# A change to a kernel

A Trainium2 kernel in Tile. Each change is traced through the code before it is run; then its result is given, and at the end why.

## The inputs

From the reference program:

~~~python
D_MODEL = 1024
BATCH = 1
SEQ = 256
DEPTH = 2
HEAD_DIM = 64
EPS = 1e-6
SWA_Q_HEADS = 8
SWA_KV_HEADS = 2
SWA_GROUP = SWA_Q_HEADS // SWA_KV_HEADS
WINDOW = 128
BLOCK = 128
SWA_WIDTH = SWA_Q_HEADS * HEAD_DIM
KV_WIDTH = SWA_KV_HEADS * HEAD_DIM
SSM_WIDTH = D_MODEL // 2
SSM_GROUP_CH = 16
SSM_GROUPS = SSM_WIDTH // SSM_GROUP_CH
SSM_STATE = 64
DT_MIN = 0.001
DT_MAX = 0.1
EVEN_IN = SWA_WIDTH + 2 * KV_WIDTH + SSM_WIDTH
EVEN_MIX = SWA_WIDTH + SSM_WIDTH
SB_HEADS = D_MODEL // HEAD_DIM
SB_WIDTH = SB_HEADS * HEAD_DIM
SB_BLOCK = 128
D_FF = -(-8 * D_MODEL // (3 * 256)) * 256
N_EVEN = (DEPTH + 1) // 2
N_ODD = DEPTH // 2
DEPTH_2 = 1
M_HEADS = 4
M_HEAD_DIM = 128
M_WIDTH = M_HEADS * M_HEAD_DIM
CONV_W = 4
CHUNK = 128
A_HEADS = 8
A_HEAD_DIM = 64
A_WIDTH = A_HEADS * A_HEAD_DIM
DIL_PATTERNS = ((128, 1), (512, 4), (2048, 16))
N_BUCKETS = 32
MAX_DISTANCE = 2048
MIX_WIDTH = M_WIDTH + A_WIDTH
IN_COLS = 3 * M_WIDTH + 2 * M_HEADS + 3 * A_WIDTH
PEER_HEADS = 8
def setup_inputs(seed=0):
    out = dict(first_inputs(seed))
    for name, value in second_inputs(seed + 1).items():
        if name != "x":
            out[name + "_2"] = value
    return out
def setup_inputs(seed=0):
    import zlib
    import numpy as np
    out = dict(_drawn_inputs(seed))
    spreads = {}
    factors = {'even_norm': 7.186,
     'q_norm': 8.0,
     'k_norm': 8.0,
     'sinks': 4.777,
     'ssm_a_re': 8.0,
     'ssm_b_re': 3.072,
     'ssm_b_im': 3.118,
     'ssm_c_re': 3.052,
     'ssm_c_im': 3.043,
     'ssm_b_glu': 8.0,
     'odd_norm': 4.078,
     'norm1_g_2': 4.67,
     'conv_b_2': 6.433,
     'ig_b_2': 200.0,
     'mh_norm_g_2': 8.0,
     'skip_m_2': 8.0,
     'qn_g_2': 8.0,
     'kn_g_2': 8.0,
     'norm2_g_2': 8.0,
     'w_query_2': 5.814,
     'sub_keys1_2': 5.986,
     'sub_keys2_2': 5.9,
     'expert_u_2': 6.449,
     'expert_v_2': 5.792}
    for name, (base, spread) in spreads.items():
        noise = np.random.default_rng([zlib.crc32(name.encode()), seed]).standard_normal(out[name].shape)
        drawn = base * np.exp(spread * noise) if base else spread * noise
        out[name] = __import__('jax').numpy.asarray(drawn.astype(out[name].dtype))
    for name, factor in factors.items():
        out[name] = (out[name] * factor).astype(out[name].dtype)
    return out
~~~

## The kernel

This version passes the check below. Parts that the changes do not touch are left out, as marked.

~~~python
import math
from contextlib import ExitStack
import numpy as np
import concourse.bass as bass
import concourse.tile as tile
from concourse import mybir
from concourse._compat import with_exitstack
F32 = mybir.dt.float32
F32R = mybir.dt.float32r
BF16 = mybir.dt.bfloat16
I32 = mybir.dt.int32
U32 = mybir.dt.uint32
AF = mybir.ActivationFunctionType
OP = mybir.AluOpType
AX = mybir.AxisListType
PSUM = bass.MemoryType.PSUM
DRAM = bass.MemoryType.DRAM
NEG = -1.0e30
# ... lines 19 to 26 left out
CC = {}
# ... lines 28 to 30 left out
    CC[_n] = (_o, _o + _w)
# ... lines 32 to 40 left out
LC = 4
# ... lines 42 to 45 left out
def tile_kernel(ctx: ExitStack, tc: tile.TileContext, x, w, eu, ev, pp, cst, rows, ifb, wif, bias, wqk, subk, out, stage=99, dbg=None):
# ... lines 47 to 49 left out
    V = nc.vector
    G = nc.gpsimd
    T = nc.tensor
    S = nc.sync
    def act(o, i, f, **k):
        return A.activation(o, i, f, **k)
    def cp(o, i):
        return A.activation(o, i, AF.Copy)
    def tt(o, a, b, op, e=None):
        return (e or V).tensor_tensor(o, a, b, op=op)
    def mul(o, a, b, e=None):
        return tt(o, a, b, OP.mult, e)
    def add(o, a, b, e=None):
        return tt(o, a, b, OP.add, e)
    def sub(o, a, b, e=None):
        return tt(o, a, b, OP.subtract, e)
    def ts(o, a, s1, s2, op0, op1=None, e=None):
        if op1 is None:
            return (e or V).tensor_scalar(o, a, s1, None, op0=op0)
        return (e or V).tensor_scalar(o, a, s1, s2, op0=op0, op1=op1)
    def stt(o, a, s, b, op0, op1, **k):
        return V.scalar_tensor_tensor(o, a, s, b, op0=op0, op1=op1, **k)
    consts = ctx.enter_context(tc.tile_pool(name="consts", bufs=1))
    acts = ctx.enter_context(tc.tile_pool(name="acts", bufs=1))
    ring = ctx.enter_context(tc.tile_pool(name="ring", bufs=1))
    dram = ctx.enter_context(tc.tile_pool(name="dram", bufs=1, space=DRAM))
    psum = ctx.enter_context(tc.tile_pool(name="psum", bufs=1, space=PSUM))
    def bank(name="mm", bufs=4):
        return psum.tile([128, 512], F32, name=name, tag=name, bufs=bufs)
    class Stream:
# ... lines 80 to 87 left out
        def load(self):
            r = self.pool.tile([128, 1024], F32, name="raw", tag="raw", bufs=self.nraw)
            S.dma_start(r, self.ap[self.i])
# ... lines 91 to 93 left out
            cp(hi, r)
            self.last = sub(lo, r, hi.bitcast(F32))
            return hi, lo
    def split(hi, lo, src, eng_hi="a"):
        if eng_hi == "a":
            cp(hi, src)
        else:
            V.tensor_copy(hi, src)
        sub(lo, src, hi.bitcast(F32))
# ... lines 103 to 105 left out
    wk = p1.enter_context(tc.tile_pool(name="wk", bufs=1))
# ... lines 107 to 110 left out
    S.dma_start(ppa, pp[:, 0:48])
    S.dma_start(xt[0], x[0:128, :])
    S.dma_start(c2[:, 0:128], cst[:, 0:128])
    S.dma_start(xt[1], x[128:256, :])
    S.dma_start(gcol, pp[:, PP["gain"][0]:PP["gain"][1]])
    def C(n):
        a, b = CC[n]
        return c2[:, a:b]
    def load_c(n, pool, np_=128, **k):
        a, b = CC[n]
        t = pool.tile([np_, b - a], F32, name="c_" + n, **k)
        S.dma_start(t, cst[:np_, a:b])
        return t
    ident = C("ident")
# ... lines 125 to 130 left out
    bfp = lambda n: bfc[:, n * 128:(n + 1) * 128]
    bfc = wk.tile([128, 384], BF16, name="bfc")
    swab = wk.tile([128, 256], BF16, name="swab")
    ones = wk.tile([128, 128], F32, name="ones")
    ifb_t = wk.tile([4, 2], F32, name="ifb_t")
    def late_consts():
        S.dma_start(c2[:, 128:256], cst[:, 128:256])
        S.dma_start(ifb_t, ifb)
        V.tensor_copy(bfp(0), C("ident"))
        for n_, k_ in ((1, "mstrict"), (2, "mincl")):
            V.tensor_copy(bfp(n_), load_c(k_, wk, tag="ctmp", bufs=1))
        V.tensor_copy(swab, load_c("swa", wk, tag="ctmp", bufs=1))
    def rsqrt(y, v, n, nm, pool=wk, e=G):
        u = pool.tile([128, n], F32, name=nm + "u", tag="rs_u%d" % n, bufs=2)
        ts(y.bitcast(I32), v.bitcast(I32), -0.5, float(0x5F3759DF), OP.mult, OP.add, e)
        for _ in range(3):
            mul(u, y, y, e)
            mul(u, u, v, e)
            ts(u, u, -0.5, 1.5, OP.mult, OP.add, e)
            mul(y, y, u, e)
        return y
    def transpose4(srcs, tag="mm"):
        p = bank(tag)
        for i, s_ in enumerate(srcs):
            T.transpose(p[:, i * 128:(i + 1) * 128], s_, ident)
        return p
    def prep(gain, acc=None):
        gi = GAINS.index(gain)
        ss = wk.tile([128, 4], F32, name="nss", tag="nss", bufs=2)
        pb = [bank() for _ in range(4)]
        for j in range(2):
            for hf in range(2):
                c = slice(hf * 512, (hf + 1) * 512)
                if acc is not None:
                    add(xt[j][:, c], xt[j][:, c], acc[j][hf])
                for k in range(4 * hf, 4 * hf + 4):
                    T.transpose(pb[k // 2][:, (k % 2) * 256 + j * 128:(k % 2) * 256 + (j + 1) * 128],
                                xt[j][:, k * 128:(k + 1) * 128], ident)
        for k in range(8):
            p = pb[k // 2][:, (k % 2) * 256:(k % 2 + 1) * 256]
            gk = gcol[:, gi, k:k + 1]
            act(xh[:, k], p, AF.Copy, scale=gk)
        for k in range(8):
            p = pb[k // 2][:, (k % 2) * 256:(k % 2 + 1) * 256]
            stt(xl[:, k], p, gcol[:, gi, k:k + 1], xh[:, k].bitcast(F32), OP.mult, OP.subtract)
        for j in range(2):
            for hf in range(2):
                sq = wk.tile([128, 512], F32, name="nsq", tag="nsq", bufs=1)
                act(sq, xt[j][:, hf * 512:(hf + 1) * 512], AF.Square, accum_out=ss[:, 2 * j + hf:2 * j + hf + 1])
        v = wk.tile([128, 2], F32, name="nv", tag="nv", bufs=2)
        s3 = ss.rearrange("p (j h) -> p j h", h=2)
        add(v, s3[:, :, 0], s3[:, :, 1], G)
        ts(v, v, 1.0 / 1024, EPS, OP.mult, OP.add, e=G)
# ... lines 184 to 187 left out
    def rows_of(r):
        dg = wk.tile([128, 2, 128], F32, name="ndg", tag="ndg", bufs=1)
        for j in range(2):
            last_dg[0] = ts(dg[:, j], ident, r[:, j:j + 1], None, OP.mult, e=G)
        p = bank()
        T.matmul(p[:, 0:256], ones, dg.rearrange("p j t -> p (j t)"), start=True, stop=True)
        rb = wk.tile([128, 256], F32, name="nrb", tag="nrb", bufs=1)
        cp(rb, p[:, 0:256])
        return rb
    def mm_ws(p, hi, lo, off, kn, rh, rl, stride=128):
        seq = ((hi, rh), (lo, rh), (hi, rl))
        for a, (l, r) in enumerate(seq):
# ... lines 200 to 203 left out
        T.matmul(p, xhi, hi, start=first, stop=False)
        T.matmul(p, xlo, hi, start=False, stop=False)
        T.matmul(p, xhi, lo, start=False, stop=last)
    def xs_block(n=512, tag="mm"):
        ps = [bank(tag), bank(tag)]
        per = 1024 // n
        for u in range(8 // per):
            hi, lo = W.next()
            for kk in range(per):
                k = u * per + kk
                for j in range(2):
                    sl = slice(j * 128, (j + 1) * 128)
# ... lines 216 to 218 left out
    def out_accum():
        return [[bank("acc", 4) for _ in range(2)] for _ in range(2)]
    def out_chunk(acc, oh, ol, first, last):
        out_chunks(acc, [(oh, ol)], first, last)
    def out_chunks(acc, os, first, last):
        ws = [W.next() for _ in os]
        for j in range(2):
            sl = slice(j * 128, (j + 1) * 128)
            for i, (oh, ol) in enumerate(os):
                hi, lo = ws[i]
                for hf in range(2):
                    c = slice(hf * 512, (hf + 1) * 512)
                    mm_xs(acc[j][hf], oh[:, sl], ol[:, sl], hi[:, c], lo[:, c], first and i == 0, last and i == len(os) - 1)
    def dump(n, ap):
        if n in dbg:
            S.dma_start(dbg[n], ap)
    def even_layer(_):
        es = ExitStack()
        sb = es.enter_context(tc.tile_pool(name="sb", bufs=1))
# ... lines 238 to 244 stand in the diff
        for i in range(2):
# ... lines 246 to 251 stand in the diff
        dt, ar, ai = t16("dt"), t16("ar"), t16("ai")
        def exp_f32(o, x_):
            ni = st.tile([128, 16], I32, name="eni", tag="eni")
            nf, r_, q_ = (st.tile([128, 16], F32, name=n_, tag=n_) for n_ in ("enf", "er", "eq"))
            sc_ = st.tile([128, 16], I32, name="esc", tag="esc")
            ts(r_, x_, -87.0, 87.0, OP.max, OP.min)
            ts(ni, r_, 1.0 / math.log(2.0), None, OP.mult)
            V.tensor_copy(nf, ni)
            stt(r_, nf, -0.693359375, r_, OP.mult, OP.add)
            stt(r_, nf, 0.693359375 - math.log(2.0), r_, OP.mult, OP.add)
            ts(sc_, nf, 8388608.0, 127.0 * 8388608.0, OP.mult, OP.add)
            ts(q_, r_, 1.0 / math.factorial(9), None, OP.mult)
            for i_ in range(8, 0, -1):
                stt(q_, q_, 1.0 / math.factorial(i_), r_, OP.add, OP.mult)
            stt(o, q_, 1.0, sc_.bitcast(F32), OP.add, OP.mult)
# ... lines 267 to 272 left out
        kf, rr, tmp = t16("kf"), t16("rr"), t16("tmp")
        ts(ki, ai, 1.0 / (2 * math.pi), None, OP.mult)
# ... lines 275 to 277 left out
        stt(rr, kf, -C1, ai, OP.mult, OP.add)
        stt(rr, kf, -C2, rr, OP.mult, OP.add)
        stt(rr, kf, -C3, rr, OP.mult, OP.add)
        ts(tmp, rr, math.pi, -2 * math.pi, OP.is_gt, OP.mult)
        add(rr, rr, tmp)
        ts(tmp, rr, -math.pi, 2 * math.pi, OP.is_lt, OP.mult)
        add(rr, rr, tmp)
        ts(rr, rr, 3.1415925, -3.1415925, OP.min, OP.max)
        sn, sh, cs = t16("sn"), t16("sh"), t16("cs")
        act(sn, rr, AF.Sin)
        act(sh, rr, AF.Sin, scale=0.5)
        mul(sh, sh, sh)
        ts(cs, sh, -2.0, 1.0, OP.mult, OP.add)
        def cmul(orr, oii, ar_, ai_, br_, bi_, shape, e=None):
            n_ = int(np.prod(shape[1:]))
            if e is G:
                b_ = st.tile([128, 4, 512], F32, name="cmG", tag="cmG")
# ... lines 295 to 297 left out
            if len(shape) == 3:
                t = [t_.rearrange("p (s q) -> p s q", s=shape[1]) for t_ in t]
# ... lines 300 to 308 left out
        pr = st.tile([128, 16, LC + 1], F32, name="pr")
        pi = st.tile([128, 16, LC + 1], F32, name="pi")
        G.memset(pr[:, :, 0:1], 1.0)
        G.memset(pi[:, :, 0:1], 0.0)
        mul(pr[:, :, 1], mag, cs)
        mul(pi[:, :, 1], mag, sn)
        for n in (1, 2):
            b3 = lambda t: t[:, :, n:n + 1].to_broadcast([128, 16, n])
            cmul(pr[:, :, n + 1:2 * n + 1], pi[:, :, n + 1:2 * n + 1], pr[:, :, 1:n + 1], pi[:, :, 1:n + 1],
                 b3(pr), b3(pi), [128, 16, n])
        lm1, den, wr, wi, t0, t1 = (t16(n) for n in ("lm1", "den", "wr", "wi", "t0", "t1"))
        lre, lim = pr[:, :, 1], pi[:, :, 1]
        ts(lm1, lre, -1.0, None, OP.add)
        mul(t0, a_re, a_re)
        mul(t1, a_im, a_im)
        add(den, t0, t1)
        V.reciprocal(den, den)
# ... lines 326 to 328 left out
        mul(wr, t0, den)
# ... lines 330 to 333 left out
        mul(wi, t2, den)
        W.prefetch()
        r = prep("even_norm")
        uP = sb.tile([128, 4, LC, 64], F32, name="uP")
        tc_ = lambda t: t.rearrange("p (c t) -> p t c", t=LC)
        pu = []
        for m in range(4):
            hi, lo = W.next()
            p = bank()
            mm_ws(p[:, :256], hi, lo, 0, 8, xh, xl)
            pu.append(p)
            if m == 0:
                continue
            if m == 1:
                rb = rows_of(r)
            for i in ((0, 1) if m == 1 else (m,)):
                mul(uP[:, i], tc_(pu[i][:, :256]), tc_(rb))
# ... lines 351 to 357 stand in the diff
        uds = ud.rearrange("(s q) t -> q s t", q=32)
        for d_ in range(LC):
            (S if d_ % 2 else A).dma_start(u4[d_ * 32:(d_ + 1) * 32, :, d_:LC].rearrange("q s t c -> q s (t c)"),
                                           uds[:, :, 0:256 - 64 * d_])
        with tc.issue_after(last_dg[0].ins):
            ec = sb.tile([128, 16, 64], F32, name="ec")
            es_ = sb.tile([128, 16, 64], F32, name="es")
            zr, zi = cs, sn
            for n in range(2):
                nr, ni = t16("zr%d" % n), t16("zi%d" % n)
                cmul(nr, ni, zr, zi, zr, zi, [128, 16], G)
                zr, zi = nr, ni
            G.memset(ec[:, :, 0:1], 1.0)
            G.memset(es_[:, :, 0:1], 0.0)
            n = 1
            while n < 64:
                bz = lambda t: t[:, :, None].to_broadcast([128, 16, n])
                cmul(ec[:, :, n:2 * n], es_[:, :, n:2 * n], ec[:, :, 0:n], es_[:, :, 0:n], bz(zr), bz(zi), [128, 16, n], G)
                if n < 32:
                    nr, ni = t16("zr%d" % (10 + n)), t16("zi%d" % (10 + n))
                    cmul(nr, ni, zr, zi, zr, zi, [128, 16], G)
                    zr, zi = nr, ni
                n *= 2
        qp = xs_block(512, "acc")
        kvp = xs_block(256, "acc")
        late_consts()
        row_small = lambda n: row_b(n, sb, S)
        qn_g, kn_g, sk = row_small("q_norm"), row_small("k_norm"), row_small("sinks")
        mul(kn_g, qn_g, kn_g)
        b_re, b_im, c_re, c_im = (ppb[:, i * 256:(i + 1) * 256].rearrange("p (s q) -> p s q", s=16) for i in range(4))
        bbt = st.tile([128, 2, 16, 16], F32, name="bbt", tag="bbt")
        bbr, bbi = bbt[:, 0], bbt[:, 1]
        bc = lambda t: t[:, :, None].to_broadcast([128, 16, 16])
        cmul(bbr, bbi, bc(wr), bc(wi), b_re, b_im, [128, 16, 16])
        cneg = st.tile([128, 16, 16], F32, name="cneg")
        ts(cneg, c_im, -1.0, None, OP.mult)
        def outer(outs, j0, terms, tags, e):
            bj = lambda t: t[:, :, j0:j0 + LC, None].to_broadcast([128, 16, LC, 16])
            bm = lambda t: t[:, :, None, :].to_broadcast([128, 16, LC, 16])
            for i, (p1_, m1_, p2_, m2_, op) in enumerate(terms):
                if tags is None:
                    b_ = st.tile([128, 2, 16, LC, 16], F32, name="cmG", tag="cmG")
                    q1, q2 = b_[:, 0], b_[:, 1]
                else:
                    q1, q2 = (st.tile([128, 16, LC, 16], F32, name="oq%d" % k, tag="oq%d" % (tags[i] + k)) for k in range(2))
                mul(q1, bj(p1_), bm(m1_), e)
                mul(q2, bj(p2_), bm(m2_), e)
                for h in range(2):
                    hs = slice(h * 64, (h + 1) * 64)
# ... lines 407 to 417 stand in the diff
        return nxt
    def norm_heads(rq, ssv, ssq, r, n, pool, e):
        rbc = lambda t: t[:, :, None].to_broadcast([128, 2, n // 2])
        r2 = pool.tile([128, 2], F32, name="r2")
        mul(r2, r, r, e)
        s3 = ssv.rearrange("p (a b) -> p a b", a=2)
        mul(s3, ssq, rbc(r2), e)
        ts(ssv, ssv, 1.0 / 64, EPS, OP.mult, OP.add, e)
        rsqrt(rq, ssv, n, "q", pool, e)
# ... lines 427 to 433 stand in the diff
        ssq = sb.tile([128, 2, 10], F32, name="ssq")
        v_t = sb.tile([128, 2, 2, 64], F32, name="v_t")
        rq = sb.tile([128, 20], F32, name="rq")
        ssv = sb.tile([128, 20], F32, name="ssv")
# ... lines 438 to 445 stand in the diff
            V.tensor_reduce(ssq[:, j], sq, axis=AX.X, op=OP.add)
        def heads(j, rq3):
            qn = sb.tile([128, 8, 64], F32, name="qn", tag="oatt", bufs=2)
            mul(qn, H8(qp[j]), rq3[:, j, 0:8, None].to_broadcast([128, 8, 64]))
            kn = sb.tile([128, 2, 64], F32, name="kn", tag="kn", bufs=2)
            mul(kn, H8(kvp[j][:, 0:128]), rq3[:, j, 8:10, None].to_broadcast([128, 2, 64]))
            mul(kn, kn, kn_g[:, None, :].to_broadcast([128, 2, 64]))
            at[j].update(qn=qn, kn=kn)
        def heads_T(j):
            js = slice(j * 128, (j + 1) * 128)
            qn, kn = at[j]["qn"], at[j]["kn"]
            p = transpose4([qn[:, 2 * i:2 * i + 2].rearrange("p a b -> p (a b)") for i in range(4)], "acc")
            act(qT[:, :, js], p.rearrange("p (c t) -> p c t", c=4), AF.Copy, scale=0.125)
# ... lines 459 to 509 stand in the diff
                p = transpose4([at[j]["sc"][:, 4 * q + k, i * 128:(i + 1) * 128] for k in range(4)], "acc")
                cp(pt[:, 4 * q:4 * q + 4], p.rearrange("p (h t) -> p h t", h=4))
            at[j]["pt%d" % i] = pt
# ... lines 513 to 530 stand in the diff
            for i in range(2):
                p = transpose4([bcd[i][:, 4 * q + k].rearrange("p j h q -> p (j h q)") for k in range(4)])
                cp(bct[i][q // 2][:, 4 * (q % 2):4 * (q % 2) + 4, :], p.rearrange("p (s n) -> p s n", s=4))
        sp = [None, None]
        def states(half):
            sp[half] = [bank(), bank()]
            for s8 in range(8):
                for i in range(2):
# ... lines 539 to 556 stand in the diff
            sr = slice(half * 8, half * 8 + 8)
            ecf, esf, rhf = f2(ec[:, sr]), f2(es_[:, sr]), f2(rho_t[:, sr])
            hm = sb.tile([128, 2, 8, 64], F32, name="hm", tag="oq%d" % half)
            hms[half] = hm
            g_ = [wk.tile([128, 2, 512], F32, name="g", tag="nxn", bufs=2) for _ in range(2)]
            g1, g2, g3, g4 = g_[0][:, 0], g_[0][:, 1], g_[1][:, 0], g_[1][:, 1]
            v8 = lambda t: t.rearrange("p (s c) -> p s c", s=8)[:, :, 0:63]
            s0, s1 = sp[half]
            return [
                lambda: mul(g1, s0, ecf),
                lambda: mul(g2, s1, esf),
                lambda: mul(g3, s1, ecf),
                lambda: mul(g4, s0, esf),
                lambda: add(g1, g1, g2),
                lambda: sub(g3, g3, g4),
                lambda: V.tensor_tensor_scan(g2, rhf, g1, 0.0, op0=OP.mult, op1=OP.add),
                lambda: V.tensor_tensor_scan(g4, rhf, g3, 0.0, op0=OP.mult, op1=OP.add),
                lambda: V.memset(hm[:, :, :, 0:1], 0.0),
                lambda: mul(g1, g2, ecf),
                lambda: mul(g3, g4, esf),
                lambda: tt(hm[:, 0, :, 1:64], v8(g1), v8(g3), OP.subtract),
                lambda: mul(g1, g2, esf),
                lambda: mul(g3, g4, ecf),
                lambda: tt(hm[:, 1, :, 1:64], v8(g1), v8(g3), OP.add),
            ]
        def run(ops):
# ... lines 583 to 590 stand in the diff
                for q in range(4):
# ... lines 592 to 611 stand in the diff
                    OP.mult, OP.add)
        def gelu(mp):
            m2 = slice(mp * 2, mp * 2 + 2)
            act(yg[:, m2], yT[:, m2], AF.Gelu_apprx_tanh)
            split(yh[:, m2], yl[:, m2], yg[:, m2])
        W.prefetch()
        for q in range(4):
# ... lines 619 to 678 stand in the diff
        W.prefetch()
        out_chunk(acc, oh[:, 1], ol[:, 1], False, False)
        W.prefetch()
        out_chunk(acc, oh[:, 2], ol[:, 2], False, False)
        W.prefetch()
        out_chunk(acc, oh[:, 3], ol[:, 3], False, False)
        os_ = sb.tile([128, 4, 256], F32, name="os", tag="oq0")
        soh = sb.tile([128, 4, 256], F32R, name="soh", tag="oq1")
        sol = sb.tile([128, 4, 256], F32R, name="sol", tag="oq2")
        sg4 = sb.tile([128, 4, 256], F32, name="sg", tag="oq3")
        for m in range(4):
            if m % 2 == 0:
                hi, lo = W.next()
                W.prefetch()
            p = bank()
            mm_ws(p[:, :256], hi, lo, (m % 2) * 512, 4, yh, yl)
            sg = sg4[:, m]
            act(sg, p[:, :256], AF.Sigmoid, bias=dbt[:, 4 + m:5 + m])
            mul(os_[:, m].rearrange("p (c t) -> p t c", t=LC), yg[:, m].rearrange("p (t c) -> p t c", t=LC),
                sg.rearrange("p (t c) -> p t c", t=LC))
            split(soh[:, m], sol[:, m], os_[:, m])
# ... lines 700 to 703 left out
    def attn_out(sb, j, sc, v_t, kvof, rd, oh, ol, tag):
        po = bank(tag, 4)
        for i in range(j + 1):
            pt = wk.tile([128, 8, 128], F32, name="pt", tag="nxn", bufs=2)
            for q in range(2):
                p = transpose4([sc[:, 4 * q + k, i * 128:(i + 1) * 128] for k in range(4)], tag)
                cp(pt[:, 4 * q:4 * q + 4], p.rearrange("p (h t) -> p h t", h=4))
            for h in range(8):
                T.matmul(po[:, h * 64:(h + 1) * 64], pt[:, h], v_t[:, i, kvof(h), :], start=(i == 0 and h == 0),
                         stop=(i == j), skip_group_check=True)
        o = sb.tile([128, 8, 64], F32, name="oatt", tag="oatt", bufs=2)
        mul(o, po.rearrange("p (h d) -> p h d", d=64), rd[:, :, None].to_broadcast([128, 8, 64]))
        p = transpose4([o[:, 2 * i:2 * i + 2].rearrange("p a b -> p (a b)") for i in range(4)], tag)
        split(oh[:, :, j * 128:(j + 1) * 128], ol[:, :, j * 128:(j + 1) * 128], p.rearrange("p (c t) -> p c t", c=4))
    def dil_attention(sb, qT, kT, v_t, oh, ol, bias_t, mult_t):
        for j in range(2):
            n = 128 * (j + 1)
            sc = sb.tile([128, 8, 256], F32, name="sc", tag="sc", bufs=1)
            for i in range(4):
                for a in range(2):
                    p = bank("acc", 4)
                    r = slice(a * 64, (a + 1) * 64)
                    T.matmul(p[:, :n], qT[r, i, j * 128:(j + 1) * 128], kT[r, i, :n], start=True, stop=True)
                    stt(sc[:, 2 * i + a, :n], p[:, :n], 0.125, bias_t[:, 2 * i + a, 256 - n:], OP.mult, OP.add)
            nm = sb.tile([128, 8], F32, name="nm", tag="nm", bufs=2)
            V.tensor_reduce(nm, sc[:, :, :n], axis=AX.X, op=OP.max, negate=True)
            den = sb.tile([128, 8], F32, name="den8", tag="den8", bufs=2)
            for h in range(8):
                act(sc[:, h, :n], sc[:, h, :n], AF.Exp, bias=nm[:, h:h + 1])
            mul(sc[:, :, :n], sc[:, :, :n], mult_t[:, None, 256 - n:].to_broadcast([128, 8, n]))
            V.tensor_reduce(den, sc[:, :, :n], axis=AX.X, op=OP.add)
            rd = sb.tile([128, 8], F32, name="rd", tag="rd", bufs=2)
            V.reciprocal(rd, den)
            attn_out(sb, j, sc, v_t, lambda h: h, rd, oh, ol, "acc")
# ... lines 738 to 741 left out
    def ffn(r, gain):
        es = ExitStack()
        sb = es.enter_context(tc.tile_pool(name="ff", bufs=1))
        acc = out_accum()
        pend = []
        for f in range(22):
            gh, gl = W.next()
            pg = bank()
            mm_ws(pg[:, :256], gh, gl, 0, 8, xh, xl)
            uh, ul = W.next()
            pu = bank()
# ... lines 753 to 765 left out
            split(hh, hl, h)
# ... lines 767 to 774 left out
    def odd_layer(r):
        es = ExitStack()
        sb = es.enter_context(tc.tile_pool(name="sbk", bufs=1))
        use_set("natural_log_exp_and_others")
        negtri, negone = load_c("negtri", sb), load_c("negone", sb)
        v_t = sb.tile([128, 2, 1024], F32, name="ov")
        for blk in range(2):
            ps = xs_block(512)
            for j in range(2):
                act(v_t[:, j, blk * 512:(blk + 1) * 512], ps[j], AF.Copy, scale=r[:, j:j + 1])
        rb = rows_of(r)
        acc = out_accum()
        pend = None
        for c in range(9):
            if c < 8:
                hi, lo = W.next()
                p = bank()
                mm_ws(p[:, :256], hi, lo, 0, 8, xh, xl)
                kT = sb.tile([128, 256], F32, name="okT", tag="okT", bufs=2)
                mul(kT, p[:, :256], rb)
                hi, lo = W.next()
                p = bank()
                mm_ws(p[:, :256], hi, lo, 0, 8, xh, xl)
                qT = sb.tile([128, 256], F32, name="oqT", tag="oqT", bufs=2)
                stt(qT, p[:, :256], 0.125, rb, OP.mult, OP.mult)
                ws = []
                for a in range(2):
                    r = slice(a * 64, (a + 1) * 64)
                    z = bank()
                    T.matmul(z[:, 0:256], kT[r, 0:128], qT[r, 0:256], start=True, stop=False, skip_group_check=True)
                    T.matmul(z[:, 256:384], kT[r, 128:256], qT[r, 128:256], start=False, stop=False, skip_group_check=True)
# ... lines 806 to 808 left out
                    act(e, e, AF.Exp, scale=-1.0)
                    act(e, e, AF.Ln, bias=1.0)
                    spl = sb.tile([128, 384], F32, name="ospl", tag="ospl", bufs=3)
                    stt(spl, zz, 0.0, e, OP.max, OP.add)
                    for o_ in (0, 256):
                        G.affine_select(spl[:, o_:o_ + 128], spl[:, o_:o_ + 128], pattern=[[1, 128]], compare_op=OP.is_gt,
                                        fill=0.0, base=0, channel_multiplier=-1)
                    T.matmul(zz, negtri, spl, start=False, stop=False, skip_group_check=True)
                    T.matmul(z[:, 128:256], negone, spl[:, 256:384], start=False, stop=False, skip_group_check=True)
                    for o_ in (0, 256):
                        T.matmul(z[:, o_:o_ + 128], bfp(0), bfp(1), start=False, stop=o_ == 256, skip_group_check=True)
                    wt = sb.tile([128, 384], F32, name="owt", tag="owt", bufs=4)
                    act(wt, zz, AF.Exp)
                    ws.append(wt)
                cur = ws
            if pend is not None:
                cc = c - 1
                po = bank()
                for a in range(2):
                    hc = slice((2 * cc + a) * 64, (2 * cc + a + 1) * 64)
                    o_ = po[a * 64:(a + 1) * 64]
                    T.matmul(o_[:, 0:256], v_t[:, 0, hc], pend[a][:, 0:256], start=True, stop=False, skip_group_check=True)
                    T.matmul(o_[:, 128:256], v_t[:, 1, hc], pend[a][:, 256:384], start=False, stop=True, skip_group_check=True)
                oh = sb.tile([128, 256], F32R, name="ooh", tag="ooh", bufs=2)
                ol = sb.tile([128, 256], F32R, name="ool", tag="ool", bufs=2)
                split(oh, ol, po[:, 0:256])
                out_chunk(acc, oh, ol, cc == 0, cc == 7)
# ... lines 836 to 840 left out
    def norm2():
        r = prep("norm2")
        rb = rows_of(r)
        for k in range(8):
# ... lines 845 to 847 left out
            split(xh[:, k], xl[:, k], f)
    def mix2(r):
        es = ExitStack()
        sb = es.enter_context(tc.tile_pool(name="m2", bufs=1))
        exp4, reset = load_c("exp4", sb, 4), load_c("reset", sb, 4)
        cvt = sb.tile([128, 20], F32, name="cvt")
        S.dma_start(cvt, pp[:, PP["cw"][0]:PP["cb"][1]])
        wqk_t = sb.tile([128, 8, 128], F32, name="wqk_t")
        S.dma_start(wqk_t, wqk)
        wif_r = sb.tile([128, 64], F32, name="wif_r")
        S.dma_start(wif_r, wif)
        mh_g, sk_g = (row_b(n, sb, S) for n in ("mh", "skip"))
        cT = sb.tile([128, 4, 256], F32, name="cT")
        for m in range(4):
            hi, lo = W.next()
            p = bank()
# ... lines 864 to 871 left out
            ts(y, u[:, 0:256], cw(0), None, OP.mult)
            for i in range(1, 4):
                stt(y, u[:, i:i + 256], cw(i), y, OP.mult, OP.add)
            act(cT[:, m], y, AF.Silu, bias=cvt[:, 16 + m:17 + m])
        wih = sb.tile([128, 64], F32R, name="wih")
        wil = sb.tile([128, 64], F32R, name="wil")
        split(wih, wil, wif_r)
        nat = sb.tile([128, 2, 8], F32, name="ifnat")
        pif = bank()
        for j in range(2):
            for k in range(8):
                sl = slice(j * 128, (j + 1) * 128)
# ... lines 884 to 896 left out
        act(ab, ab, AF.Exp, scale=-1.0)
        act(ab, ab, AF.Ln, bias=1.0)
        stt(ls, fg, 0.0, ab, OP.min, OP.subtract)
        V.tensor_tensor_scan(bcum, reset, ls, 0.0, op0=OP.mult, op1=OP.add)
# ... lines 901 to 913 left out
        act(em, em, AF.Exp, scale=-1.0)
        act(iw, rM[:, 128:256], AF.Exp, scale=-1.0, bias=m1)
        act(w0, ra[:, 0:128], AF.Exp, bias=negM[:, 127:128])
        pc = bank()
        for i, s_ in enumerate((ra[:, 0:128], ra[:, 128:256], em[:, 0:128], em[:, 128:256], iw, w0)):
# ... lines 919 to 921 left out
        qT = sb.tile([128, 4, 256], F32, name="mqT")
        kT = sb.tile([128, 4, 256], F32, name="mkT")
# ... lines 924 to 937 left out
        da = das.enter_context(tc.tile_pool(name="da", bufs=1))
        bias_t = da.tile([128, 8, 256], F32, name="bias_t")
        S.dma_start(bias_t, bias)
        qn_g, kn_g = (row_b(n, da, S) for n in ("qn", "kn"))
        gqk = qn_g
        mul(gqk, qn_g, kn_g)
        qp = xs_block(512, "acc")
        kp = xs_block(512, "acc")
        ssq = da.tile([128, 2, 16], F32, name="ssq2")
        for j in range(2):
            sq = da.tile([128, 16, 64], F32, name="sq2", tag="sq2", bufs=1)
# ... lines 949 to 951 left out
        rq = da.tile([128, 32], F32, name="rq2")
        ssv = da.tile([128, 32], F32, name="ssv2")
        rq3 = norm_heads(rq, ssv, ssq, r, 32, da, V)
# ... lines 955 to 994 left out
        for c in range(2):
            t0 = slice(c * 128, (c + 1) * 128)
            p = bank()
            for h in range(4):
                T.matmul(p[:, h * 128:(h + 1) * 128], exp4[:, h * 128:(h + 1) * 128], negM[:, t0], start=h == 0, stop=False,
                         skip_group_check=True)
# ... lines 1001 to 1054 left out
        acc = out_accum()
# ... lines 1056 to 1098 left out
    p2 = ctx.enter_context(tc.tile_pool(name="p2", bufs=1))
# ... lines 1100 to 1112 left out
    def q_step(m):
# ... lines 1114 to 1116 left out
        qT = p2.tile([128, 256], F32, name="pqT", tag="cand", bufs=2)
# ... lines 1118 to 1121 left out
        sc = scs[:, m * 256:(m + 1) * 256].rearrange("p (j k) -> p j k", j=2)
# ... lines 1123 to 1153 left out
        V.tensor_reduce(gs, gt, axis=AX.X, op=OP.add)
# ... lines 1155 to 1168 left out
    def top_d(j, i, h):
        d_ = st_j[j]
        oh = p2.tile([128, 16, 16], F32, name="toh", tag="cand", bufs=2)
# ... lines 1172 to 1174 left out
    def top_e(j):
# ... lines 1176 to 1178 left out
        for i, s_ in enumerate((f(d_["e12"][:, 0]), f(d_["e12"][:, 1]), f(d_["gt"]))):
            T.transpose(p[:, i * 128:(i + 1) * 128], s_, ident)
        js = slice(j * 128, (j + 1) * 128)
# ... lines 1182 to 1246 left out
    acc = out_accum()
# ... lines 1248 to 1268 left out
def _xs(Wm, n=512):
    K, N = Wm.shape
    per = 1024 // n
# ... lines 1272 to 1305 left out
def pack(I):
    I = {k: np.asarray(v) for k, v in I.items()}
# ... lines 1308 to 1368 left out
    bias = np.where(ok_[:, None], I["rel_bias_2"][_bucket(d)].transpose(0, 2, 1), np.float32(NEG)).astype(np.float32)
# ... lines 1370 to 1389 left out
~~~

## The check

Each version is built for the chip and then run in the instruction-level simulator with its race detector on. The run must end, and the outputs must be finite and agree with the reference within bounds. A version can fail by a data race, a semaphore race, a deadlock, NaN or inf, wrong values, a read of memory that it has not written, or a refusal by the build. The simulator fills memory that was never written with NaN and refuses most reads of bytes that still belong to an earlier tile. Tile gives a tile its slot at its first write; tiles of one tag take their slots in the order in which the code first writes them, while other ready work may be reordered; a deadlock over slots is found when the kernel is built. The race detector takes semaphore waits and drains, with what follows from them, as order. Queue order serves between TensorE's matmuls and transposes, except in the row-tile case below; on another engine it does not order a compute instruction's write after an earlier compute instruction's read, whatever the distance. It also counts as data races, when nothing orders them, two engines on one PSUM bank and 32-partition quadrant, reads included; two matmuls from different row tiles of one tiling mode into one bank and quadrant; and two Pool instructions in which different Q7 cores both read or both write the same 16 partitions, the cores being counted from each operand's start partition. A wait on an engine's compute instruction covers its earlier compute instructions. Most reads of SBUF or PSUM bytes last written under another tensor's name are refused, padding included.

## Change 1, to the kernel above

~~~diff
--- before.py
+++ after.py
@@ -238,7 +238,6 @@
         at = st = sb
         ppb = st.tile([128, 1024], F32, name="ppb", tag="ppb")
         dbt = sb.tile([128, 8], F32, name="dbt")
-        hmask = sb.tile([128, 2], F32, name="hmask")
         u4 = sb.tile([128, 16, 4, 64], F32, name="u4")
         G.memset(u4[:, :, 0:3, :], 0.0)
         bcd = [st.tile([128, 16, LC, 2, 16], F32, name="bcd%d" % i, tag="bcd%d" % i) for i in range(2)]
@@ -246,6 +245,8 @@
             G.memset(bcd[i], 0.0)
         clr = sb.tile([128, 2, 16, LC, 2, 16], F32, name="clr")
         G.memset(clr, 0.0)
+        cbd = sb.tile([128, 2, 16, 2, 16], F32, name="cbd", tag="sc", bufs=1)
+        G.memset(cbd, 0.0)
         def t16(n, w_=16):
             return st.tile([128, w_], F32, name=n)
         a_re, a_im = ppa[:, 0:16], ppa[:, 16:32]
@@ -351,7 +352,6 @@
             if m == 1:
                 S.dma_start(ppb, pp[:, PP["b_re"][0]:PP["c_im"][1]])
                 S.dma_start(dbt, pp[:, PP["d"][0]:PP["bglu"][1]])
-                S.dma_start(hmask, cst[:, CC["hmask"][0]:CC["hmask"][1]])
         dump("u", uP)
         ud = dram.tile([512, 256], F32, name="ud")
         S.dma_start(ud.rearrange("(m q) t -> q m t", m=4), uP.rearrange("q m t c -> q m (t c)"))
@@ -407,11 +407,15 @@
                     tt(outs[i][hs, :, :, h, :], q1[hs], q2[hs], op, e)
         outer(bcd, 0, ((pr, bbr, pi, bbi, OP.subtract), (pr, bbi, pi, bbr, OP.add)), (0, 2), V)
         outer([clr[:, i] for i in range(2)], 1, ((pr, c_re, pi, cneg, OP.add), (pr, cneg, pi, c_re, OP.subtract)), None, G)
+        for h in range(2):
+            hs = slice(h * 64, (h + 1) * 64)
+            G.tensor_copy(cbd[hs, 0, :, h], c_re[hs])
+            G.tensor_copy(cbd[hs, 1, :, h], cneg[hs])
         rho_t = sb.tile([128, 16, 64], F32, name="rho_t")
         cp(rho_t, rho[:, :, None].to_broadcast([128, 16, 64]))
         G.memset(rho_t[:, :, 0:1], 0.0)
         with tc.manual_schedule(engines={mybir.EngineType.PE, mybir.EngineType.DVE, mybir.EngineType.Activation}):
-            acc = even_core(sb, r, qp, kvp, kn_g, sk, bcd, bbt, c_re, cneg, clr, u4, uP, ec, es_, rho_t, hmask, dbt)
+            acc = even_core(sb, r, qp, kvp, kn_g, sk, bcd, cbd, clr, u4, uP, ec, es_, rho_t, dbt)
         W.prefetch()
         nxt = prep("ffn0", acc)
         es.close()
@@ -427,7 +431,7 @@
         rq3 = rq.rearrange("p (a b) -> p a b", a=2)
         mul(rq3, rq3, rbc(r), e)
         return rq3
-    def even_core(sb, r, qp, kvp, kn_g, sk, bcd, bbt, c_re, cneg, clr, u4, uP, ec, es_, rho_t, hmask, dbt):
+    def even_core(sb, r, qp, kvp, kn_g, sk, bcd, cbd, clr, u4, uP, ec, es_, rho_t, dbt):
         H8 = lambda t: t.rearrange("p (h d) -> p h d", d=64)
         oh = sb.tile([128, 4, 256], F32R, name="oh")
         ol = sb.tile([128, 4, 256], F32R, name="ol")
@@ -438,8 +442,11 @@
         qT = sb.tile([128, 4, 256], F32, name="qT", tag="qT")
         kT = sb.tile([128, 256], F32, name="kT")
         at = [{}, {}]
+        nsk = sb.tile([128, 8], F32, name="nsk")
+        wu = sb.tile([128, 8], F32, name="wu")
+        ts(nsk, sk, -1.0, None, OP.mult, None, G)
         def squares(j):
-            sq = sb.tile([128, 10, 64], F32, name="sq", tag="sc", bufs=1)
+            sq = sb.tile([128, 10, 64], F32, name="sq", tag="qT")
             act(sq[:, 0:8], H8(qp[j]), AF.Square)
             act(sq[:, 8:10], H8(kvp[j][:, 0:128]), AF.Square)
             act(v_t[:, j], H8(kvp[j][:, 128:256]), AF.Copy, scale=r[:, j:j + 1])
@@ -459,51 +466,48 @@
             p = bank("acc")
             T.transpose(p[:, :128], kn.rearrange("p a b -> p (a b)"), ident)
             cp(kT[:, js], p[:, :128])
-        def scores(j):
+        def scores(j, b):
             n = 128 * (j + 1)
             js = slice(j * 128, (j + 1) * 128)
-            nb = 2 * (j + 1)
-            per = 8 // nb
-            pb = [bank("acc") for _ in range(nb)]
-            for b in range(nb // 2):
-                for a_ in range(2):
-                    p = pb[2 * b + a_]
-                    rr = slice(a_ * 64, (a_ + 1) * 64)
-                    for i in range(per):
-                        o = p[:, i * n:(i + 1) * n]
-                        T.matmul(o, qT[rr, per * b + i, js], kT[rr, :n], start=i == 0, stop=False, skip_group_check=True)
-                        T.matmul(o, bfp(0), swab[:, 256 - n:], start=False, stop=True, skip_group_check=True)
-            at[j].update(pb=pb, n=n, per=per)
-        def smax(j):
-            n, per, pb = at[j]["n"], at[j]["per"], at[j]["pb"]
-            mx = sb.tile([128, 4, 2], F32, name="mx", tag="mx", bufs=2)
-            for k, p in enumerate(pb):
-                b, a_ = k // 2, k % 2
-                V.tensor_reduce(mx[:, per * b:per * b + per, a_], p[:, 0:per * n].rearrange("p (i s) -> p i s", i=per), axis=AX.X,
-                                op=OP.max)
-            mx = mx.rearrange("p i a -> p (i a)")
-            tt(mx, mx, sk, OP.max)
-            nm = sb.tile([128, 8], F32, name="nm", tag="nm", bufs=2)
-            ts(nm, mx, -1.0, None, OP.mult)
-            e8 = sb.tile([128, 8], F32, name="e8", tag="e8", bufs=2)
-            add(e8, sk, nm)
-            at[j].update(nm=nm, e8=e8)
-        def exps(j):
-            n, per, pb, nm, e8 = (at[j][k] for k in ("n", "per", "pb", "nm", "e8"))
-            den = sb.tile([128, 8], F32, name="den8", tag="den8", bufs=2)
-            sc = sb.tile([128, 8, 256], F32, name="sc", tag="sc", bufs=1)
-            for h in range(8):
-                i, a_ = h // 2, h % 2
-                act(sc[:, h, :n], pb[2 * (i // per) + a_][:, (i % per) * n:(i % per + 1) * n], AF.Exp, bias=nm[:, h:h + 1],
-                    accum_out=den[:, h:h + 1])
-            act(e8, e8, AF.Exp)
-            at[j].update(den=den, sc=sc)
+            per = 4 // (j + 1)
+            pb = [bank("acc") for _ in range(2)]
+            for a_ in range(2):
+                rr = slice(a_ * 64, (a_ + 1) * 64)
+                for i in range(per):
+                    o = pb[a_][:, i * n:(i + 1) * n]
+                    T.matmul(o, qT[rr, per * b + i, js], kT[rr, :n], start=i == 0, stop=False, skip_group_check=True)
+                    T.matmul(o, bfp(0), swab[:, 256 - n:], start=False, stop=True, skip_group_check=True)
+            at[j]["pb%d" % b] = pb
+        def smax(j, b):
+            n, per, pb = 128 * (j + 1), 4 // (j + 1), at[j]["pb%d" % b]
+            if b == 0:
+                for k, w_ in (("mx", 8), ("nm", 8), ("e8", 8), ("den", 8)):
+                    at[j][k] = sb.tile([128, w_], F32, name=k, tag=k + "8", bufs=2)
+                at[j]["sc"] = sb.tile([128, 8, 256], F32, name="sc", tag="sc", bufs=1)
+            hs = slice(2 * per * b, 2 * per * (b + 1))
+            mx, nm, e8 = (at[j][k][:, hs] for k in ("mx", "nm", "e8"))
+            for a_ in range(2):
+                V.tensor_reduce(mx[:, a_::2], pb[a_][:, 0:per * n].rearrange("p (i s) -> p i s", i=per), axis=AX.X, op=OP.max)
+            stt(nm, mx, -1.0, nsk[:, hs], OP.mult, OP.min)
+            add(e8, sk[:, hs], nm)
+        def exps(j, b):
+            n, per, pb = 128 * (j + 1), 4 // (j + 1), at[j]["pb%d" % b]
+            for a_ in range(2):
+                for i in range(per):
+                    h = 2 * (per * b + i) + a_
+                    act(at[j]["sc"][:, h, :n], pb[a_][:, i * n:(i + 1) * n], AF.Exp, bias=at[j]["nm"][:, h:h + 1],
+                        accum_out=at[j]["den"][:, h:h + 1])
+            if b == j:
+                act(at[j]["e8"], at[j]["e8"], AF.Exp)
         def recip(j):
             den, e8 = at[j]["den"], at[j]["e8"]
             add(den, den, e8)
             rd = sb.tile([128, 8], F32, name="rd", tag="rd", bufs=2)
             V.reciprocal(rd, den)
             at[j]["rd"] = rd
+        def scaled(j, i):
+            x_ = at[j]["sc"][:, :, i * 128:(i + 1) * 128]
+            mul(x_, x_, at[j]["rd"][:, :, None].to_broadcast([128, 8, 128]))
         def probs_T(j, i):
             pt = sb.tile([128, 8, 128], F32, name="pt", tag="oq%d" % (2 + i))
             for q in range(2):
@@ -513,18 +517,12 @@
         def values(j, i):
             if i == 0:
                 at[j]["po"] = bank("acc")
-            for h in range(8):
-                T.matmul(at[j]["po"][:, h * 64:(h + 1) * 64], at[j]["pt%d" % i][:, h], v_t[:, i, h % 2, :],
-                         start=(i == 0 and h == 0), stop=(i == j), skip_group_check=True)
-        def scaled(j):
-            o = sb.tile([128, 8, 64], F32, name="oatt", tag="oatt", bufs=2)
-            mul(o, H8(at[j]["po"]), at[j]["rd"][:, :, None].to_broadcast([128, 8, 64]))
-            at[j]["o"] = o
-        def out_T(j):
-            at[j]["pT"] = transpose4([at[j]["o"][:, 2 * i:2 * i + 2].rearrange("p a b -> p (a b)") for i in range(4)], "mm")
+            for a_ in range(2):
+                T.matmul(at[j]["po"][a_ * 64:(a_ + 1) * 64].rearrange("p (c t) -> p c t", c=4), v_t[:, i, a_, :],
+                         at[j]["pt%d" % i][:, a_::2, :], start=i == 0, stop=i == j)
         def out_split(j):
             js = slice(j * 128, (j + 1) * 128)
-            split(oh[:, :, js], ol[:, :, js], at[j]["pT"].rearrange("p (c t) -> p c t", c=4))
+            split(oh[:, :, js], ol[:, :, js], at[j]["po"].rearrange("p (c t) -> p c t", c=4))
         bct = [[sb.tile([128, 8, 128], F32, name="bct%d%d" % (i, q), tag="oq%d" % (2 * i + q)) for q in range(2)]
                for i in range(2)]
         def inputs_T(q):
@@ -539,18 +537,21 @@
                     T.matmul(sp[half][i][:, s8 * 64:(s8 + 1) * 64], bct[i][half][:, s8], u4[:, half * 8 + s8, LC - 1],
                              start=True, stop=True)
         kt = sb.tile([128, 16, 32], F32, name="kt", tag="bbt")
-        pk = [None]
-        def taps(ss):
-            if pk[0] is None:
-                pk[0] = bank()
-            for s_ in ss:
+        tk = [None]
+        def taps():
+            p = bank()
+            for m in range(4):
                 for i in range(2):
-                    T.matmul(pk[0][:, s_ * 16:(s_ + 1) * 16], bcd[i][:, s_].rearrange("p j h q -> p (j h q)"),
-                             (c_re, cneg)[i][:, s_], start=i == 0, stop=i == 1)
-        def taps_out():
-            mul(kt.rearrange("p s (h q) -> p s h q", h=2),
-                pk[0][:, 0:256].rearrange("p (s q) -> p s q", s=16)[:, :, None, :].to_broadcast([128, 16, 2, 16]),
-                hmask[:, None, :, None].to_broadcast([128, 16, 2, 16]))
+                    for q in range(4):
+                        T.matmul(p[q * 32:(q + 1) * 32, m * 128:(m + 1) * 128],
+                                 cbd[:, i, 4 * m + q].rearrange("p h q -> p (h q)"),
+                                 bcd[i][:, 4 * m + q].rearrange("p j h q -> p (j h q)"), start=i == 0, stop=i == 1,
+                                 skip_group_check=True)
+            tk[0] = sb.tile([128, 4, 128], F32, name="tk", tag="oatt", bufs=2)
+            cp(tk[0], p.rearrange("p (m n) -> p m n", m=4))
+        def taps_T():
+            p = transpose4([tk[0][:, m] for m in range(4)])
+            cp(kt, p.rearrange("p (s n) -> p s n", s=16))
         f2 = lambda t: t.rearrange("p s c -> p (s c)")
         hms = [None, None]
         def scan_ops(half):
@@ -583,8 +584,6 @@
             for f in ops:
                 f()
         yb = [None, None]
-        pc = [None, None]
-        yc = sb.tile([128, 16, 64], F32, name="yc", tag="cmG")
         def own(mp):
             yb[mp] = bank()
             for m in (2 * mp, 2 * mp + 1):
@@ -592,20 +591,14 @@
                     T.matmul(yb[mp][q * 32:(q + 1) * 32, (m % 2) * 256:(m % 2 + 1) * 256], kt[:, 4 * m + q],
                              u4[:, 4 * m + q].rearrange("p t c -> p (t c)"), start=m % 2 == 0, stop=False, skip_group_check=True)
         def carried(mp):
-            pc[mp] = bank()
-            for s8 in range(8):
-                s_ = mp * 8 + s8
-                for i in range(2):
-                    T.matmul(pc[mp][:, s8 * 64:(s8 + 1) * 64], clr[:, i, s_].rearrange("p j h q -> p (j h q)"),
-                             hms[mp][:, i, s8], start=i == 0, stop=i == 1)
-        def carried_out(mp):
-            cp(yc[:, mp * 8:mp * 8 + 8], pc[mp].rearrange("p (s c) -> p s c", s=8))
-        def carried_T(mp):
             y4 = yb[mp].rearrange("p (m t c) -> p m t c", m=2, t=LC)
-            for q in range(4):
+            for m in range(2):
                 for t_ in range(LC):
-                    T.matmul(y4[q * 32:(q + 1) * 32, :, t_], ident[:, t_ * 32:(t_ + 1) * 32], yc[:, mp * 8 + q:mp * 8 + 8:4],
-                             start=False, stop=t_ == LC - 1, skip_group_check=True)
+                    for i in range(2):
+                        for q in range(4):
+                            T.matmul(y4[q * 32:(q + 1) * 32, m, t_],
+                                     clr[:, i, mp * 8 + m * 4 + q, t_].rearrange("p h q -> p (h q)"), hms[mp][:, i, m * 4 + q],
+                                     start=False, stop=i == 1 and t_ == LC - 1, skip_group_check=True)
         def skip(mp):
             for m in range(2 * mp, 2 * mp + 2):
                 stt(yT[:, m], uP[:, m].rearrange("p t c -> p (t c)"), dbt[:, m:m + 1], yb[mp][:, (m % 2) * 256:(m % 2 + 1) * 256],
@@ -619,60 +612,56 @@
             inputs_T(q)
         squares(0)
         squares(1)
-        rq3 = norm_heads(rq, ssv, ssq, r, 20, sb, V)
+        rq3 = norm_heads(rq, ssv, ssq, r, 20, sb, G)
         states(0)
         states(1)
+        r0 = scan_ops(0)
+        run(r0[:6])
         heads(0, rq3)
         heads(1, rq3)
         heads_T(0)
+        taps()
         heads_T(1)
-        r0 = scan_ops(0)
-        run(r0[:6])
-        scores(0)
-        taps(range(8))
+        act(wu, sk, AF.Exp)
+        scores(0, 0)
+        scores(1, 0)
+        taps_T()
         run(r0[6:8])
-        smax(0)
-        exps(0)
+        smax(0, 0)
+        exps(0, 0)
+        own(0)
         run(r0[8:])
+        recip(0)
+        scaled(0, 0)
+        smax(1, 0)
+        probs_T(0, 0)
+        exps(1, 0)
+        values(0, 0)
+        scores(1, 1)
+        smax(1, 1)
+        exps(1, 1)
+        out_split(0)
+        carried(0)
         r1 = scan_ops(1)
-        run(r1[:4])
-        probs_T(0, 0)
-        taps(range(8, 16))
-        recip(0)
-        values(0, 0)
-        run(r1[4:6])
-        scaled(0)
-        taps_out()
-        carried(0)
-        scores(1)
-        run(r1[6:8])
-        out_T(0)
-        out_split(0)
-        smax(1)
-        carried_out(0)
-        exps(1)
+        run(r1[:8])
+        recip(1)
+        scaled(1, 0)
+        probs_T(1, 0)
+        scaled(1, 1)
+        values(1, 0)
+        probs_T(1, 1)
+        values(1, 1)
         run(r1[8:])
-        own(0)
-        own(1)
-        carried_T(0)
-        recip(1)
-        probs_T(1, 0)
-        carried(1)
-        values(1, 0)
-        carried_out(1)
-        probs_T(1, 1)
-        carried_T(1)
-        values(1, 1)
+        out_split(1)
         yT = sb.tile([128, 4, 256], F32, name="yT", tag="qT")
         yg = sb.tile([128, 4, 256], F32, name="yg", tag="bcd0")
         yhl = sb.tile([128, 2, 4, 256], F32R, name="yhl", tag="bcd1")
         yh, yl = yhl[:, 0], yhl[:, 1]
+        own(1)
+        carried(1)
         skip(0)
         gelu(0)
-        scaled(1)
-        out_T(1)
         skip(1)
-        out_split(1)
         gelu(1)
         acc = out_accum()
         out_chunk(acc, oh[:, 0], ol[:, 0], True, False)
~~~

### Trace

1. The hunks, in order.
 - `hmask` and its DMA go. `cbd` [128,2,16,2,16] takes tag `sc` with a Pool memset; two pairs of Pool copies fill it from `c_re`/`cneg`.
 - `even_core` loses `bbt`, `c_re`, `cneg`, `hmask` and gains `cbd`.
 - `nsk` (Pool) and `wu` appear; `sq` moves from tag `sc` to tag `qT`.
 - `scores`/`smax`/`exps` split by half-group b, two `acc` banks each.
 - `scaled` now scales `sc` before the transpose; `values` writes `po` already transposed; `out_T` goes.
 - `taps` is rebuilt with `tk` (tag `oatt`) and `taps_T`; `carried` accumulates straight into `yb`; `yc`, `pc`, `carried_T` go.
 - `norm_heads` moves to Pool, and the call order changes.

2. `cbd`: who writes before the read? `G.memset(cbd, 0.0)` covers all 1024 floats. `G.tensor_copy(cbd[hs, 0, :, h], c_re[hs])` has [64,16,16] on both sides. Half h of the partitions is nonzero only in column block h. Both operands are SBUF, so Pool may take them. `cneg` is written by `ts` on VectorE earlier. Every byte is written under the name `cbd`.

3. Tag `sc`, bufs=1 (8 KiB slot, `cbd` 4 KiB). First writes go `cbd`, `sc` of j=0 in `exps(0,0)`, `sc` of j=1 in `exps(1,0)`. `cbd`'s last reader is `taps`, before `scores(0,0)` on TensorE. The readers of `sc` 0 are `scaled(0,0)` and the transposes of `probs_T(0,0)`, both ahead of `exps(1,0)`. That `smax(1,0)` calls `tile()` earlier does not matter, since the slot comes at the first write. No cycle here.

4. Tag `qT`: `sq`(0), `sq`(1), `qT`, `yT`. `sq` is 2560 bytes in a 4096-byte slot. The reduces free it before `heads_T(0)` writes `qT`. `yT` is first written in `skip(0)`, after `scores(1,1)`, the last reader of `qT`. Closed.

5. `acc`, four banks. `qp` and `kvp` fill all four; `heads(0)` and `heads(1)` read them last, before `heads_T(0)` needs two. `heads_T` takes 2+2, freed by ScalarE copies. `scores(0,0)` and `scores(1,0)` take 2+2. `probs_T(0,0)` needs two: the pair of `scores(0,0)`, freed by `exps(0,0)`. `values(0,0)` needs one and `scores(1,1)` two: `exps(1,0)` frees a pair first, and the transpose banks are freed by `cp`. Live peak there is `po` plus two scores banks. In the last trip `out_split(0)` and `exps(1,1)` have freed theirs before `probs_T(1,0)`.

6. `mm`, four banks. `states(0)` and `states(1)` take all four. `taps` needs one: `run(r0[:6])` contains the four multiplies that read `sp[0]`, earlier on VectorE, so two are free. `taps_T` takes the other, `own(0)` reuses the one that `cp(tk[0], ...)` frees. `sp[1]` stays until `run(r1[:8])`, then `own(1)` has room. TensorE never waits on a bank whose reader is behind it.

7. `taps` accumulation. Does a start flag destroy a sum? For m=0: i=0 for q=0..3 (quadrants 0..3), then i=1. At m=1, q=0 the start clears quadrant 0's bits for the whole bank, but m=0 is complete; the Trainium skill's PSUM page says the bits are cleared and the data is kept. Values: row (h,q'), column (j,h2,q2) sums over half h; `bcd` is zero there for h2≠h, so the old mask is reproduced. The transpose puts column m*128+q*32+n at s=4m+q, n, which is `rearrange("p (s n) -> p s n", s=16)`. `tk` is the third `oatt` tile; `qn` 0 is released by `heads_T(0)`, printed before `taps`.

8. `smax`. j=0: per=4, hs=0:8; j=1: per=2, hs=0:4 then 4:8. `mx[:, a_::2]` gives per elements, head 2i+a. `min(-mx, -sk)` equals the old negated maximum. `nsk` is written by Pool from `sk`, its argument positions match `ts`. `e8` is exponentiated only at b==j, when all eight columns exist. `den` gets all eight columns before `recip`.

9. `values`. po[a*64+d, c, t] sums v[s,d]·pt[s,2c+a,t]; the old transposed `o` had partition a*64+d and chunk c. The two a_ outputs are quadrants 0-1 and 2-3, so the second start does not clear the first, and i=1 at j=1 adds. N = 4·128 = 512, one bank. `rd` scales [t,h] before the transpose, the same factor. j=0 scales columns 0:128; j=1 both halves, each before its `probs_T`.

10. `carried`. Output quadrant q, columns m, t_; stationary clr[:, i, mp*8+m*4+q, t_], moving hm[:, i, m*4+q]. First: m=0,t=0,i=0,q=0; last: s8=7,t=3,i=1. `own(mp)` set the bits over all 512 columns in each quadrant (start at even m, odd m overwrites cleared bits), so start=False adds. All matmuls use K=128, so no row tiles meet. `hm` is fully written, column 0 by memset and 1:64 by the rest. `carried(0)` follows `r0[8:]`, `carried(1)` follows `r1[8:]`.

11. The `oq` tags: `pt` i=0 in `oq2` after `bct[1][0]`, read last in `states(0)`; `pt`(1,0) after `values(0,0)`; `pt`(1,1) in `oq3` after `states(1)`; `hm` in `oq0`/`oq1` after states. `scan_ops(1)` takes the `nxn` pair after `r0` ends. Closed.

12. Cross-engine cycle? VectorE's `out_split(0)` waits for ScalarE's `cp`, behind `exps(1,1)`, behind `smax(1,1)`, already issued on VectorE; `scores(1,1)` waits for nothing later. `heads` wait for Pool's `norm_heads`, which reads only SBUF (`ssq`, `r`), legal for Pool.

13. Pool cores: copies at partition 64 use cores 0-3 where the memset used 4-7. The overlapping write is a dependency that Tile waits on. Reads of `c_re` at partition 64 beside the `outer` multiplies on Pool share no written byte; is that pair ordered? In printed order each `tt(outs[i][hs...])` depends on both products, so its wait covers them, and the copies' cores then match those of the last `tt`. Reordering, or the later full-width Pool writes to `nsk`, leaves some doubt.

14. Space: `cbd`, `tk` and `sq` sit in existing slots; only `nsk` and `wu` are new, small, while `hmask` goes. `wu` is written and never read.

15. Forecast: slots, banks, flags and indices all close. The riskiest new access is the half-partition Pool copy into `cbd`, closed by the dependency on `G.memset(cbd, 0.0)` and by the waits in `outer`. A pass is expected, with a Pool race as the residual.

Verdict before the run: it passes the check (chance of passing: 77 in 100).

### Result

The version passed the check.

## Why change 1 passed

A near version deadlocked:

~~~text
DeadlockException: Deadlock detected!
Tile raw_1355 (needed by I-1356, InstDMACopy from kernel.py::90) is waiting for a slot of tag 'raw' (without tag= or offset=, a tile's tag is its name) of pool 'ring' (bufs=4); all of that tag's slots are held by raw_1291, raw_1309, raw_1327, raw_1349.
Tile acc_1031 (needed by I-1032, InstMatmult from kernel.py::155) is waiting for a slot of tag 'acc' (without tag= or offset=, a tile's tag is its name) of pool 'psum' (bufs=4); all of that tag's slots are held by acc_1010, acc_1011, acc_1012, acc_1013.
If the tiles on a line above must be live at the same time, raise bufs= for their tag or give some of them another tag.
[cut]
~~~

From that version to this one (the hunks that bear on the fault; one other is left out):

~~~diff
--- before.py
+++ after.py
@@ -466,43 +467,37 @@
             T.transpose(p[:, :128], kn.rearrange("p a b -> p (a b)"), ident)
             cp(kT[:, js], p[:, :128])
-        def scores(j):
+        def scores(j, b):
             n = 128 * (j + 1)
             js = slice(j * 128, (j + 1) * 128)
-            nb = 2 * (j + 1)
-            per = 8 // nb
-            pb = [bank("acc") for _ in range(nb)]
-            for b in range(nb // 2):
-                for a_ in range(2):
-                    p = pb[2 * b + a_]
-                    rr = slice(a_ * 64, (a_ + 1) * 64)
-                    for i in range(per):
-                        o = p[:, i * n:(i + 1) * n]
-                        T.matmul(o, qT[rr, per * b + i, js], kT[rr, :n], start=i == 0, stop=False, skip_group_check=True)
-                        T.matmul(o, bfp(0), swab[:, 256 - n:], start=False, stop=True, skip_group_check=True)
-            at[j].update(pb=pb, n=n, per=per)
-        def smax(j):
-            n, per, pb = at[j]["n"], at[j]["per"], at[j]["pb"]
-            mx = sb.tile([128, 4, 2], F32, name="mx", tag="mx", bufs=2)
-            for k, p in enumerate(pb):
-                b, a_ = k // 2, k % 2
-                V.tensor_reduce(mx[:, per * b:per * b + per, a_], p[:, 0:per * n].rearrange("p (i s) -> p i s", i=per), axis=AX.X,
-                                op=OP.max)
-            mx = mx.rearrange("p i a -> p (i a)")
-            tt(mx, mx, sk, OP.max)
-            nm = sb.tile([128, 8], F32, name="nm", tag="nm", bufs=2)
-            ts(nm, mx, -1.0, None, OP.mult)
-            e8 = sb.tile([128, 8], F32, name="e8", tag="e8", bufs=2)
-            add(e8, sk, nm)
-            at[j].update(nm=nm, e8=e8)
-        def exps(j):
-            n, per, pb, nm, e8 = (at[j][k] for k in ("n", "per", "pb", "nm", "e8"))
-            den = sb.tile([128, 8], F32, name="den8", tag="den8", bufs=2)
-            sc = sb.tile([128, 8, 256], F32, name="sc", tag="sc", bufs=1)
-            for h in range(8):
-                i, a_ = h // 2, h % 2
-                act(sc[:, h, :n], pb[2 * (i // per) + a_][:, (i % per) * n:(i % per + 1) * n], AF.Exp, bias=nm[:, h:h + 1],
-                    accum_out=den[:, h:h + 1])
-            act(e8, e8, AF.Exp)
-            at[j].update(den=den, sc=sc)
+            per = 4 // (j + 1)
+            pb = [bank("acc") for _ in range(2)]
+            for a_ in range(2):
+                rr = slice(a_ * 64, (a_ + 1) * 64)
+                for i in range(per):
+                    o = pb[a_][:, i * n:(i + 1) * n]
+                    T.matmul(o, qT[rr, per * b + i, js], kT[rr, :n], start=i == 0, stop=False, skip_group_check=True)
+                    T.matmul(o, bfp(0), swab[:, 256 - n:], start=False, stop=True, skip_group_check=True)
+            at[j]["pb%d" % b] = pb
+        def smax(j, b):
+            n, per, pb = 128 * (j + 1), 4 // (j + 1), at[j]["pb%d" % b]
+            if b == 0:
+                for k, w_ in (("mx", 8), ("nm", 8), ("e8", 8), ("den", 8)):
+                    at[j][k] = sb.tile([128, w_], F32, name=k, tag=k + "8", bufs=2)
+                at[j]["sc"] = sb.tile([128, 8, 256], F32, name="sc", tag="sc", bufs=1)
+            hs = slice(2 * per * b, 2 * per * (b + 1))
+            mx, nm, e8 = (at[j][k][:, hs] for k in ("mx", "nm", "e8"))
+            for a_ in range(2):
+                V.tensor_reduce(mx[:, a_::2], pb[a_][:, 0:per * n].rearrange("p (i s) -> p i s", i=per), axis=AX.X, op=OP.max)
+            stt(nm, mx, -1.0, nsk[:, hs], OP.mult, OP.min)
+            add(e8, sk[:, hs], nm)
+        def exps(j, b):
+            n, per, pb = 128 * (j + 1), 4 // (j + 1), at[j]["pb%d" % b]
+            for a_ in range(2):
+                for i in range(per):
+                    h = 2 * (per * b + i) + a_
+                    act(at[j]["sc"][:, h, :n], pb[a_][:, i * n:(i + 1) * n], AF.Exp, bias=at[j]["nm"][:, h:h + 1],
+                        accum_out=at[j]["den"][:, h:h + 1])
+            if b == j:
+                act(at[j]["e8"], at[j]["e8"], AF.Exp)
         def recip(j):
             den, e8 = at[j]["den"], at[j]["e8"]
@@ -628,19 +623,22 @@
         taps()
         heads_T(1)
-        act(wu, wu, AF.Exp)
-        scores(0)
+        act(wu, sk, AF.Exp)
+        scores(0, 0)
+        scores(1, 0)
         taps_T()
         run(r0[6:8])
-        smax(0)
-        exps(0)
+        smax(0, 0)
+        exps(0, 0)
         own(0)
         run(r0[8:])
         recip(0)
         scaled(0, 0)
-        scores(1)
+        smax(1, 0)
         probs_T(0, 0)
+        exps(1, 0)
         values(0, 0)
-        smax(1)
-        exps(1)
+        scores(1, 1)
+        smax(1, 1)
+        exps(1, 1)
         out_split(0)
         carried(0)
~~~

The easiest break was a cycle between the four `acc` banks and the single `sc` slot. `exps` for j=1 cannot write its `sc` until `probs_T(0, 0)` has transposed the j=0 `sc`. Those transposes need two `acc` banks.

In the near version `scores(1)` opened `nb` = 4 banks at once, ahead of `probs_T(0, 0)` on a scheduled TensorE. Only `exps(1)` could release them, and it was placed after the transposes and their `cp` on a scheduled ScalarE, which closes the cycle even without `sc`; the lines shown of the message do not list `sc`. The message fits: an InstMatmult tile, `acc_1031`, waits while `acc_1010` to `acc_1013` hold the tag. The message does not name the functions, but `kernel.py::155` is the `T.transpose` line of `transpose4`. Four consecutive tile numbers match the four banks that `scores(1)` opens at once, and the 17 numbers from 1014 to 1030 match its 16 matmuls and the `pt` tile of `probs_T(0, 0)`, whose first transpose is then the waiter. The `raw` line is likely weight loading stalled behind that, not a separate cause.

Here `scores(1, 0)` opens only `pb = [bank("acc") for _ in range(2)]`. The pair of `scores(0, 0)`, freed by `exps(0, 0)`, serves the two transposes; their `cp` frees them and the read of `sc` ends. `exps(1, 0)` then runs and frees its pair, so `scores(1, 1)`, moved after `values(0, 0)`, finds room beside `po`.

The deciding rule, on slots of one tag, comes from the message and the code. The near version gave no program, so nothing of it reaches a chip.

The trace in hindsight. Steps 3 and 5 decided it: the `sc` order, which the near version had too, and the two banks per `scores` call, which it lacked.

Step 5 is false in "Live peak there is po plus two scores banks". Before `exps(1, 0)` finishes, its two banks, `po` and the first bank of `scores(1, 1)` can all be held, four of four; the second bank of `scores(1, 1)` waits for `exps(1, 0)`, which depends on nothing later.

Step 13 left a doubt about Pool cores, reordering and `nsk`; the simulator's pass settles it for the checker only.

To carry over. When attention blocks are interleaved on a fixed engine order, count the PSUM banks a later block opens before an earlier block's transposes, and check whether the release of those banks needs a single-slot tile that the same transposes must first read, or is placed after those transposes or their `cp` on a scheduled engine.
